# A change to a kernel

A Trainium2 kernel in raw Bass. Each change is traced through the code before it is run; then its result is given, and at the end why.

## The inputs

From the reference program:

~~~python
D_MODEL = 1024
BATCH = 1
SEQ = 512
DEPTH = 1
D_LRU = 1024
LRU_HEADS = 16
LRU_HEAD_DIM = D_LRU // LRU_HEADS
CONV_WIDTH = 4
LRU_C = 8.0
D_POOL = 512
POOL_WINDOWS = (2, 4, 8, 16)
POOL_GROUPS = len(POOL_WINDOWS)
POOL_GROUP_DIM = D_POOL // POOL_GROUPS
D_IN = 2 * D_LRU + D_POOL + 2 * D_MODEL
N_GROUPS = 4
EXPERTS_PER_GROUP = 8
N_EXPERTS = N_GROUPS * EXPERTS_PER_GROUP
TOP_K_EXPERT = 2
D_EXPERT = 512
EXPERT_BLOCK = 256
PLE_DIM = 256
EPS = 1e-6
kernel_name = "hybrid_rglru_pool_hmoe_ple"
_drawn_inputs = setup_inputs
def setup_inputs(seed: int = 0) -> dict:
    key = jax.random.key(seed)
    ks = jax.random.split(key, 32)
    L, D = DEPTH, D_MODEL
    nrm = lambda k, shape, scale: jax.random.normal(k, shape, jnp.float32) * scale
    a_lo, a_hi = 0.9 ** (1.0 / LRU_C), 0.999 ** (1.0 / LRU_C)
    a0 = jax.random.uniform(ks[9], (L, D_LRU), jnp.float32, a_lo, a_hi)
    return {
        "x": nrm(ks[0], (BATCH, SEQ, D), 1.0),
        "p": nrm(ks[1], (DEPTH, BATCH, SEQ, PLE_DIM), 1.0),
        "norm_mix_g": 1.0 + nrm(ks[2], (L, D), 0.05),
        "w_in": nrm(ks[3], (L, D, D_IN), D ** -0.5),
        "conv_w": nrm(ks[4], (L, CONV_WIDTH, D_LRU), CONV_WIDTH ** -0.5),
        "conv_b": nrm(ks[5], (L, D_LRU), 0.02),
        "w_rg": nrm(ks[6], (L, LRU_HEADS, LRU_HEAD_DIM, LRU_HEAD_DIM), LRU_HEAD_DIM ** -0.5),
        "b_rg": nrm(ks[7], (L, D_LRU), 0.02),
        "w_ig": nrm(ks[8], (L, LRU_HEADS, LRU_HEAD_DIM, LRU_HEAD_DIM), LRU_HEAD_DIM ** -0.5),
        "b_ig": nrm(ks[10], (L, D_LRU), 0.02),
        "lru_lambda": jnp.log(a0) - jnp.log1p(-a0),
        "w_pool": nrm(ks[11], (L, POOL_GROUPS, POOL_GROUP_DIM, POOL_GROUP_DIM), POOL_GROUP_DIM ** -0.5),
        "pool_scale": 1.0 + nrm(ks[12], (L, D_POOL), 0.05),
        "w_up_a": nrm(ks[13], (L, D_LRU, D), D_LRU ** -0.5),
        "w_up_b": nrm(ks[14], (L, D_POOL, D), D_POOL ** -0.5),
        "w_out": nrm(ks[15], (L, D, D), D ** -0.5),
        "norm_ffn_g": 1.0 + nrm(ks[16], (L, D), 0.05),
        "w_router_group": nrm(ks[17], (L, D, N_GROUPS), D ** -0.5),
        "b_router_group": nrm(ks[18], (L, N_GROUPS), 0.01),
        "w_router_expert": nrm(ks[19], (L, D, N_EXPERTS), D ** -0.5),
        "b_router_expert": nrm(ks[20], (L, N_EXPERTS), 0.01),
        "w_gate_e": nrm(ks[21], (L, N_EXPERTS, D, D_EXPERT), D ** -0.5),
        "w_up_e": nrm(ks[22], (L, N_EXPERTS, D, D_EXPERT), D ** -0.5),
        "w_down_e": nrm(ks[23], (L, N_EXPERTS, D_EXPERT, D), D_EXPERT ** -0.5),
        "norm_ple_g": 1.0 + nrm(ks[24], (L, D), 0.05),
        "w_ple": nrm(ks[25], (L, PLE_DIM, D), PLE_DIM ** -0.5),
        "w_ple_gate": nrm(ks[26], (L, D, D), D ** -0.5),
        "final_norm_g": 1.0 + nrm(ks[27], (D,), 0.05),
    }
def setup_inputs(seed=0):
    import zlib
    import numpy as np
    out = dict(_drawn_inputs(seed))
    spreads = {}
    factors = {'b_rg': 23.68,
     'b_ig': 17.827,
     'b_router_group': 3.137,
     'b_router_expert': 3.835,
     'norm_ple_g': 6.846}
    for name, (base, spread) in spreads.items():
        noise = np.random.default_rng([zlib.crc32(name.encode()), seed]).standard_normal(out[name].shape)
        drawn = base * np.exp(spread * noise) if base else spread * noise
        out[name] = __import__('jax').numpy.asarray(drawn.astype(out[name].dtype))
    for name, factor in factors.items():
        out[name] = (out[name] * factor).astype(out[name].dtype)
    return out
~~~

## The kernel

This version passes the check below. Parts that the changes do not touch are left out, as marked.

~~~python
from contextlib import ExitStack
import concourse.bass as bass
from concourse import mybir
ALU = mybir.AluOpType
ACT = mybir.ActivationFunctionType
AX = mybir.AxisListType
F32 = mybir.dt.float32
F32R = mybir.dt.float32r
BF16 = mybir.dt.bfloat16
I32 = mybir.dt.int32
U32 = mybir.dt.uint32
P = 128
EPS = 1e-6
LRU_C = 8.0
WINDOWS = (2, 4, 8, 16)
GELU_CUBIC = 0.044715
GELU_SCALE = 1.5957691216057308
SLOTS = 8
SLOT = 4096
C = 64
UNROLL = 8
BIG = 1e30
def build(nc, x, p, norm_mix_g, w_in, conv_w, conv_b, w_rg, b_rg, w_ig, b_ig, lru_lambda, w_pool, pool_scale,
          w_up_a, w_up_b, w_out, norm_ffn_g, w_router_group, b_router_group, w_router_expert, b_router_expert,
          w_gate_e, w_up_e, w_down_e, norm_ple_g, w_ple, w_ple_gate, final_norm_g, out):
    _, S, D = x.shape
    TT = S // P
    KD = D // P
    NX = conv_w.shape[2] // P
    NB = w_up_b.shape[1] // P
    NG = b_router_group.shape[1]
    NE = b_router_expert.shape[1]
    PG = NE // NG
    FE = w_gate_e.shape[3]
    KF = FE // P
    KP = p.shape[3] // P
    NL = NG + NE
    HALF = D // 2
    FAR = 4096
# ... lines 40 to 44 left out
    FIRST_MERGE = 5
    FIRST_OUT = len(blocks) - 2
# ... lines 47 to 49 left out
    for n, (kind, first, _) in enumerate(blocks):
# ... lines 51 to 55 left out
    y_rows = nc.dram_tensor("expert_rows", [2 * S, D], F32, kind="Internal").ap()
    y_halves = y_rows.rearrange("r (h d) -> (r h) d", h=2)
    ctx = ExitStack()
    with ctx:
        def sb(name, shape, dt=F32):
            return ctx.enter_context(nc.sbuf_tensor(name, shape, dt))
        def sem(name):
            return ctx.enter_context(nc.semaphore(name))
        def sb_twin(name, words):
            offset = -(-nc.sbuf_base // 32) * 32
            return sb(name, [P, words]), [
                nc.alloc_sbuf_tensor_at(f"{name}_rounded{w // SLOT}", [P, min(SLOT, words - w)], F32R, offset=offset + 4 * w)
                for w in range(0, words, SLOT)]
        PAD = WINDOWS[-1]
        W = PAD + S
        ring_words, slot_r = sb_twin("ring", SLOTS * SLOT)
        ring = ring_words[:, :].rearrange("p (s w) -> p s w", s=SLOTS)
        r1, (r1_r,) = sb_twin("r1", KD * S)
        r2, (r2_r,) = sb_twin("r2", KD * S)
        r3, (r3_r,) = sb_twin("r3", KD * S)
        r4, (r4_r,) = sb_twin("r4", NB * W)
        gain = sb("gain", [P, D])
        junk = sb("junk", [P, D])
        h1 = r1[:, :].rearrange("p (i d) -> p i d", i=TT)
        xin = r2[:, :].rearrange("p (i d) -> p i d", i=TT)
        ha = r2[:, :].rearrange("p (c t) -> p c t", c=NX)
        u2 = r2[:, :].rearrange("p (i d) -> p i d", i=TT)
# ... lines 83 to 96 left out
        uT_high = r1_r[:, :].rearrange("p (k t) -> p k t", k=KD)
        uT_low = slot_r[0][:, :].rearrange("p (k t) -> p k t", k=KD)
# ... lines 99 to 103 left out
        merged_low = r3_r[:, :].rearrange("p (k t) -> p k t", k=KD)
        def block_half(slot, h):
            return slot.rearrange("p (k f) -> p k f", k=KD)[:, 4 * h:4 * h + 4, :]
        def high_half(n, h):
            return block_half(slot_r[1 + 2 * (n % 2)][:, :], h)
        def whole_half(n, h):
            return block_half(ring[:, 2 + 2 * (n % 2), :], h)
        def low_half(n, h):
            return block_half(slot_r[2 + 2 * (n % 2)][:, :], h)
        def gate_a(j):
            return (junk, gain)[j % 4 // 2][:, (j % 2) * S:(j % 2 + 1) * S]
# ... lines 115 to 117 left out
        def r3_part(n):
            nonlocal o
            o += n
            return r3[:, o - n:o]
# ... lines 122 to 128 left out
        NV = 8 * NX + NB
# ... lines 130 to 136 left out
        before = sb("before", [P, P], BF16)
# ... lines 138 to 144 left out
        rstd = sb("rstd", [P, 4 * TT])
# ... lines 146 to 162 left out
        bank = [ctx.enter_context(nc.psum_tensor(f"bank{b}", [P, 512], F32)) for b in range(8)]
# ... lines 164 to 167 left out
        gain_in = sem("gain_in")
        slot_full = [sem(f"slot_full{s}") for s in range(SLOTS)]
# ... lines 170 to 179 left out
        norm_done = sem("norm_done")
# ... lines 181 to 183 left out
        ut_ready = sem("ut_ready")
# ... lines 185 to 187 left out
        ut_low = sem("ut_low")
# ... lines 189 to 248 left out
        ple_psum = sem("ple_psum")
        ple_ready = sem("ple_ready")
        h2_ready = sem("h2_ready")
        pg_psum = sem("pg_psum")
        pg_sig = sem("pg_sig")
        h3_ready = sem("h3_ready")
        stored = sem("stored")
        def slots_at(m):
            return 16 * (m // SLOTS + 1)
        bank_read = {"xa": conv_done, "xb": xb_copied, "ya": ya_used, "ga": gate_a_ready, "ua": up_a_used,
                     "gb": gate_b_ready, "ub": up_b_used, "out": h1_ready}
        def split_high(act, n, h):
            act.wait_ge(half_in[n % 2][h], 16 * sum(1 for m, g in halves if m <= n and m % 2 == n % 2 and g == h))
            nc.scalar.activation(high_half(n, h), whole_half(n, h), ACT.Copy).then_inc(high_ready, 1)
        def split_low(eng, api, n, h):
            eng.wait_ge(high_ready, halves.index((n, h)) + 1)
            api.tensor_tensor(low_half(n, h), whole_half(n, h), high_half(n, h),
                              ALU.subtract).then_inc(low_ready[low_engine[n, h]], 1)
        def lows_at(n, h):
            at = [x for x in halves if low_engine[x] == low_engine[n, h]]
            return low_ready[low_engine[n, h]], at.index((n, h)) + 1
        def wslot(n, k):
            return ring[:, n % SLOTS, :].rearrange("p (k f) -> p k f", k=k)
        T_PLE = 0
        T_PG = T_PLE + 1
        s0 = T_PLE % SLOTS
        wple = ring[:, s0, 0:KP * D].rearrange("p (k n) -> p k n", k=KP)
        p_rows = ring[:, s0, KP * D:KP * D + TT * KP * P].rearrange("p (i n) -> p i n", i=TT)
        pT = ring[:, s0, KP * D + TT * KP * P:KP * D + 2 * TT * KP * P].rearrange("p (k t) -> p k t", k=KP)
        y_back = ring[:, (s0 + 3) % SLOTS:(s0 + 3) % SLOTS + 2, :].rearrange("p s (i k d) -> p (s i) k d", i=2, k=2)
        ple = ring[:, (s0 + 5) % SLOTS, :].rearrange("p (i d) -> p i d", i=TT)
        u3T = ring[:, (s0 + 6) % SLOTS, :].rearrange("p (k t) -> p k t", k=KD)
        u3 = u2
        fin = ring[:, (s0 + 7) % SLOTS, :].rearrange("p (i d) -> p i d", i=TT)
        psig = r3[:, 0:2 * HALF].rearrange("p (b d) -> p b d", b=2)
        block = ctx.enter_context(nc.Block())
        @block.sync
        def _(sp):
            for i in range(TT):
                sp.dma_start(xin[:, i, :], x[0, i * P:(i + 1) * P, :]).then_inc(x_in[i], 16)
            def dense(w, k0, cols):
                return w[0].rearrange("(k p) n -> p k n", p=P)[:, k0:k0 + 4, cols:cols + 512]
            def small_loads():
# ... lines 292 to 298 left out
                for w, src in enumerate((w_rg, w_ig)):
                    for odd in range(2):
                        sp.dma_start(diag[64 * odd:64 * odd + 64, :, w, 64 * odd:64 * odd + 64],
                                     src[0].rearrange("(c two) i j -> two i c j", two=2)[odd]).then_inc(lru_in, 16)
                sp.dma_start(wpool, w_pool[0].rearrange("g i j -> i g j")).then_inc(lru_in, 16)
                sp.dma_start(wrt[:, :, 0:NG], w_router_group[0].rearrange("(k p) n -> p k n", p=P)).then_inc(lru_in, 16)
                sp.dma_start(wrt[:, :, NG:NL], w_router_expert[0].rearrange("(k p) n -> p k n", p=P)).then_inc(lru_in, 16)
                sp.dma_start(brt[:, 0:NG], b_router_group[0].partition_broadcast(P)).then_inc(lru_in, 16)
                sp.dma_start(brt[:, NG:NL], b_router_expert[0].partition_broadcast(P)).then_inc(lru_in, 16)
            for n, h in halves:
# ... lines 309 to 319 left out
            def load_expert(m, e):
                n, k, w = m, (KD, KD, KF)[m % 3], (w_gate_e, w_up_e, w_down_e)[m % 3]
                src = w[0, e].rearrange("(k p) n -> p k n", p=P) if isinstance(e, int) else \
                    w[0, bass.ds(e, 1)].rearrange("o (k p) n -> p (o k) n", p=P)
                sp.dma_start(wslot(n, k), src).then_inc(slot_full[n % SLOTS], 16)
# ... lines 325 to 333 left out
            with sp.Fori(0, rounds) as r:
                with sp.Fori(0, NE // UNROLL) as g:
# ... lines 336 to 338 left out
                    def wait_expert_read(m):
                        q = m - SLOTS
                        sp.wait_ge((gate_psum, gate_up_psum, y_psum)[q % 3], n0 + (q // 3 + 1))
# ... lines 342 to 348 left out
                    with sp.Else():
                        wait_expert_read(3 * UNROLL)
                        sp.dma_start(wple, w_ple[0].rearrange("(k p) n -> p k n", p=P)).then_inc(slot_full[s0], 16)
                        sp.dma_start(p_rows, p[0, 0].rearrange("(i p) n -> p i n", p=P)).then_inc(slot_full[s0], 16)
                        wg = w_ple_gate[0].rearrange("(k p) n -> p k n", p=P)
                        for h in range(2):
                            wait_expert_read(3 * UNROLL + 1 + h)
                            sp.dma_start(wslot(T_PG + h, KD), wg[:, :, h * HALF:(h + 1) * HALF]).then_inc(
                                slot_full[(T_PG + h) % SLOTS], 16)
            sp.wait_ge(row_free, rounds * NE + 4)
            for i in range(TT):
                for k in range(2):
                    sp.dma_start(y_back[:, i, k, :], y_rows[k * S + i * P:k * S + (i + 1) * P, :]).then_inc(y_in[i], 16)
            for i in range(TT):
                sp.wait_ge(norm_done, 3 * TT + i + 1)
                sp.dma_start(out[0, i * P:(i + 1) * P, :], fin[:, i, :]).then_inc(stored, 16)
            sp.wait_ge(stored, 16 * TT)
        @block.gpsimd
        def _(pool):
            steps = 0
            def after(ins):
                nonlocal steps
                steps += 1
                ins.then_inc(pool_step, 1)
                pool.wait_ge(pool_step, steps)
            nc.gpsimd.memset(eps[:, :], EPS).then_inc(const_ready, 1)
            nc.gpsimd.memset(ident[:, :], 0.0).then_inc(pool_step, 1)
            nc.gpsimd.memset(before[:, :], 1.0).then_inc(pool_step, 1)
            steps = 2
            pool.wait_ge(pool_step, 2)
            nc.gpsimd.affine_select(out=ident[:, :], in_=ident[:, :], compare_op=ALU.not_equal, fill=1.0, base=0,
                                    pattern=[[-1, P]], channel_multiplier=1).then_inc(const_ready, 1)
            nc.gpsimd.memset(diag[:, :, :, :], 0.0).then_inc(zero_ready, 1)
            nc.gpsimd.affine_select(out=before[:, :], in_=before[:, :], compare_op=ALU.is_gt, fill=0.0, base=0,
                                    pattern=[[1, P]], channel_multiplier=-1).then_inc(const_ready, 1)
            nc.gpsimd.memset(ones[:, :], 1.0).then_inc(const_ready, 1)
            nc.gpsimd.iota(iota[:, :], pattern=[[1, C]], base=0, channel_multiplier=0,
                           allow_small_or_imprecise_dtypes=True).then_inc(const_ready, 1)
# ... lines 387 to 396 left out
            def low(n):
                for h in range(2):
                    if low_engine[n, h] == "pool":
                        split_low(pool, nc.gpsimd, n, h)
# ... lines 401 to 420 left out
            low(5)
            pool.wait_ge(rounds_ready, 1)
            rounds = pool.value_load(rounds_i[0:1, 0:1], min_val=1, max_val=S // C)
            pool.sem_inc(row_free, 4)
            last_row = pool.to_reg(4 * S - 1)
            def release_row(n0, m):
                pool.wait_ge(scattered[m % 4], n0 * 4 + 16 * (m // 4 + 1))
                pool.sem_inc(row_free, 1)
            with pool.Fori(0, rounds) as r:
                with pool.Fori(0, NE // UNROLL) as g:
                    n0 = pool.snap((r * (NE // UNROLL) + g) * UNROLL)
                    for m in range(UNROLL):
                        pool.wait_ge(y_stored, n0 + (m + 2))
                        pool.sem_inc(rows_taken, 1)
                        nc.gpsimd.indirect_dma_start(
# ... lines 436 to 439 left out
                            release_row(n0, m - 2)
                    for m in (UNROLL - 2, UNROLL - 1):
                        release_row(n0, m)
        @block.scalar
        def _(act):
            steps = 0
            def after(ins):
                nonlocal steps
                steps += 1
                ins.then_inc(act_chain, 1)
                act.wait_ge(act_chain, steps)
            act.dma_start(gain[:, :], norm_mix_g[0].partition_broadcast(P)).then_inc(gain_in, 16)
            def norm(q, src):
                after(nc.scalar.activation(junk[:, :], src, ACT.Square, accum_out=ssq[:, q:q + 1]))
                nc.scalar.activation(std[:, q:q + 1], ssq[:, q:q + 1], ACT.Sqrt, bias=eps[:, 0:1],
                                     scale=1.0 / D).then_inc(std_done, 1)
            def copy_transposed(q, dst, banks):
                i, h = q // 2, q % 2
                act.wait_ge(ut_psum, q + 1)
                dst_k = dst[:, 4 * h:4 * h + 4, (i % TT) * P:(i % TT + 1) * P]
                nc.scalar.activation(dst_k, bank[banks[q % 4]][:, :].rearrange("p (k t) -> p k t", k=4),
                                     ACT.Copy).then_inc(ut_ready, 1)
            act.wait_ge(const_ready, 1)
            for i in range(TT):
# ... lines 464 to 477 left out
            def conv_tap(c):
                t = position["xa", c]
                act.wait_ge(tile_done, t + 1)
                if c >= 4:
                    act.wait_ge(gates_psum, c - 3)
                    act.wait_ge(scan_done, c - 3)
                nc.scalar.activation(xc[:, c % 4, :], bank[t % 4][:, :], ACT.Identity, bias=col(4, c),
                                     scale=tap(3, c)).then_inc(conv_base, 1)
            def lru_gates(c):
                b = c % 2
                act.wait_ge(gates_psum, c + 1)
                if c >= 2:
                    act.wait_ge(scan_done, c - 1)
                after(nc.scalar.activation(lru_t[:, b, :], bank[4 + 2 * b][:, :], ACT.Sigmoid, bias=col(5, c)))
                nc.scalar.activation(lru_i[:, b, :], bank[5 + 2 * b][:, :], ACT.Sigmoid, bias=col(6, c)).then_inc(i_ready, 1)
                nc.scalar.activation(lru_t[:, b, :], lru_t[:, b, :], ACT.Tanh, scale=decay[:, c:c + 1]).then_inc(tanh_ready, 1)
                act.wait_ge(tanh_ready, c + 1)
                act.wait_ge(sqrt_free, c + 1)
                nc.scalar.activation(lru_t[:, b, :], lru_t[:, b, :], ACT.Sqrt, scale=-4.0).then_inc(sqrt_ready, 1)
            def pool_copy(g):
                t = position["xb", g]
                act.wait_ge(tile_done, t + 1)
                nc.scalar.activation(xbp[:, g, PAD:W], bank[t % 4][:, :], ACT.Copy).then_inc(xb_copied, 1)
            def gelu(c):
                t = position["ya", c]
                b = c % 2
                act.wait_ge(tile_done, t + 1)
                if c >= 2:
                    act.wait_ge(ya_used, c - 1)
                nc.scalar.activation(gel[:, b, :], bank[t % 4][:, :], ACT.Square).then_inc(sq_ready, 1)
                act.wait_ge(garg_ready, c + 1)
                nc.scalar.activation(gel[:, b, :], gel[:, b, :], ACT.Sigmoid, scale=GELU_SCALE).then_inc(gsig_ready, 1)
            def ha_split(c):
                act.wait_ge(ha_ready, c + 1)
                nc.scalar.activation(ha_high[:, c, :], ha[:, c, :], ACT.Copy).then_inc(ha_high_ready, 1)
            def pool_scaled(g):
                act.wait_ge(mixed, g + 1)
                nc.scalar.activation(hb_high[:, g, :], bank[4 + g][:, :], ACT.Copy,
                                     scale=prm[:, 8 * NX + g:8 * NX + g + 1]).then_inc(hb_ready, 1)
            def merge_gate(kind, j):
                t = position[kind, j]
                act.wait_ge(tile_done, t + 1)
                if kind == "gb":
                    nc.scalar.activation(merged[:, j, :], bank[t % 4][:, :], ACT.Sigmoid).then_inc(gate_b_ready, 1)
                else:
                    if j >= 4:
                        act.wait_ge(merged_sum, j - 3)
                    nc.scalar.activation(gate_a(j), bank[t % 4][:, :], ACT.Sigmoid).then_inc(gate_a_ready, 1)
            def merged_split(j):
                act.wait_ge(merged_sum, j + 1)
                nc.scalar.activation(merged_high[:, j, :], merged[:, j, :], ACT.Copy).then_inc(merged_high_ready, 1)
            for t, (kind, c) in enumerate(tiles):
# ... lines 530 to 548 left out
                if t >= 2 and tiles[t - 2][0] == "xa":
                    lru_gates(tiles[t - 2][1])
            act.dma_start(gain[:, :], norm_ffn_g[0].partition_broadcast(P)).then_inc(gain_in, 16)
            for i in range(TT):
                act.wait_ge(h1_ready, TT + i + 1)
# ... lines 554 to 560 left out
            nc.scalar.activation(g4[:, 3, :, :], g4[:, 0, :, :], ACT.Exp).then_inc(gexp_ready, 1)
            act.wait_ge(ediff_ready, 1)
            nc.scalar.activation(t4[:, 7, :], t4[:, 6, :], ACT.Exp).then_inc(eexp_ready, 1)
            act.wait_ge(rounds_ready, 1)
            rounds = act.value_load(rounds_i[0:1, 0:1], min_val=1, max_val=S // C)
            def copy_rows(n):
                act.wait_ge(xrow_psum, n)
                nc.scalar.activation(xrow, bank[0][:, :], ACT.Copy).then_inc(xrow_ready, 1)
            def copy_xT(b, n):
                act.wait_ge(xT_psum, n)
                nc.scalar.activation(xT[:, b, :, :].rearrange("p (h j) c -> p j h c", h=2),
                                     bank[4][:, :].rearrange("p (j h c) -> p j h c", j=4, h=2), ACT.Copy).then_inc(xT_ready, 1)
            copy_rows(1)
            copy_xT(0, 1)
# ... lines 575 to 580 left out
                        nc.scalar.activation(sig, bank[2][:, 0:FE // 2], ACT.Sigmoid).then_inc(sig_ready, 1)
                        copy_rows(n0 + (m + 2))
                        copy_xT(1 - b, n0 + (m + 2))
            for i in range(TT):
                for h in range(2):
                    q = 2 * i + h
                    act.wait_ge(ple_psum, q + 1)
                    nc.scalar.activation(ple[:, i, h * HALF:(h + 1) * HALF], bank[q % 4][:, :], ACT.Copy).then_inc(ple_ready, 1)
            act.dma_start(gain[:, :], norm_ple_g[0].partition_broadcast(P)).then_inc(gain_in, 16)
            for i in range(TT):
                act.wait_ge(h2_ready, i + 1)
                norm(2 * TT + i, h1[:, i, :])
                if i >= 1:
                    copy_transposed(2 * (2 * TT + i - 1), u3T, (4, 5, 6, 7))
                    copy_transposed(2 * (2 * TT + i - 1) + 1, u3T, (4, 5, 6, 7))
            copy_transposed(6 * TT - 2, u3T, (4, 5, 6, 7))
            copy_transposed(6 * TT - 1, u3T, (4, 5, 6, 7))
            act.wait_ge(norm_done, 3 * TT)
            act.dma_start(gain[:, :], final_norm_g.partition_broadcast(P)).then_inc(gain_in, 16)
            for i in range(TT):
                for h in range(2):
                    q = 2 * i + h
                    act.wait_ge(pg_psum, q + 1)
                    if q >= 2:
                        act.wait_ge(h3_ready, q - 1)
                    nc.scalar.activation(psig[:, q % 2, :], bank[q % 4][:, :], ACT.Sigmoid).then_inc(pg_sig, 1)
                act.wait_ge(h3_ready, 2 * i + 2)
                norm(3 * TT + i, h1[:, i, :])
        @block.vector
        def _(dve):
            v = nc.vector
            steps = 0
            def after(ins):
                nonlocal steps
                steps += 1
                ins.then_inc(dve_chain, 1)
                dve.wait_ge(dve_chain, steps)
            def normalise(q, src, dst):
                dve.wait_ge(std_done, q + 1)
                after(v.reciprocal(rstd[:, q:q + 1], std[:, q:q + 1]))
                v.scalar_tensor_tensor(out=dst, in0=src, scalar=rstd[:, q:q + 1], in1=gain[:, :], op0=ALU.mult,
                                       op1=ALU.mult).then_inc(norm_done, 1)
            def uT_split(q):
                i, h = q // 2, q % 2
                dve.wait_ge(ut_ready, q + 1)
                part = slice(4 * h, 4 * h + 4), slice(i * P, (i + 1) * P)
                v.tensor_tensor(uT_low[:, part[0], part[1]], bank[4 + q % 4][:, :].rearrange("p (k t) -> p k t", k=4),
                                uT_high[:, part[0], part[1]], ALU.subtract).then_inc(ut_low, 1)
            dve.wait_ge(gain_in, 16)
            for i in range(TT):
                normalise(i, xin[:, i, :], xin[:, i, :])
# ... lines 632 to 659 left out
            def conv(c):
                t = position["xa", c]
                z, y = bank[t % 4], xc[:, c % 4, :]
                dve.wait_ge(conv_base, c + 1)
                for d in (1, 2, 3):
                    ins = v.scalar_tensor_tensor(out=y[:, d:S], in0=z[:, 0:S - d], scalar=tap(3 - d, c), in1=y[:, d:S],
                                                 op0=ALU.mult, op1=ALU.add)
                    if d < 3:
                        after(ins)
                    else:
                        ins.then_inc(conv_done, 1)
# ... lines 671 to 683 left out
            def gelu(c):
                t, b = position["ya", c], c % 2
                y, w = bank[t % 4], gel[:, b, :]
                dve.wait_ge(sq_ready, c + 1)
                after(v.tensor_scalar(w, w, GELU_CUBIC, 1.0, ALU.mult, ALU.add))
                v.tensor_tensor(w, w, y[:, :], ALU.mult).then_inc(garg_ready, 1)
                dve.wait_ge(gsig_ready, c + 1)
                v.tensor_tensor(w, w, y[:, :], ALU.mult).then_inc(ya_used, 1)
                dve.wait_ge(ya_used, c + 1)
                dve.wait_ge(scan_done, c + 1)
                v.tensor_tensor(ha[:, c, :], ha[:, c, :], w, ALU.mult).then_inc(ha_ready, 1)
            def ha_split(c):
                dve.wait_ge(ha_high_ready, c + 1)
                v.tensor_tensor(ha_low[:, c, :], ha[:, c, :], ha_high[:, c, :], ALU.subtract).then_inc(ha_low_ready, 1)
            def pool_split(g):
                dve.wait_ge(hb_ready, g + 1)
                v.scalar_tensor_tensor(out=hb_low[:, g, :], in0=bank[4 + g][:, :],
                                       scalar=prm[:, 8 * NX + g:8 * NX + g + 1], in1=hb_high[:, g, :], op0=ALU.mult,
                                       op1=ALU.subtract).then_inc(hb_low_ready, 1)
            def merge_up(kind, j):
                t = position[kind, j]
                dve.wait_ge(tile_done, t + 1)
                if kind == "ub":
                    dve.wait_ge(gate_b_ready, j + 1)
                    v.tensor_tensor(merged[:, j, :], merged[:, j, :], bank[t % 4][:, :], ALU.mult).then_inc(up_b_used, 1)
                else:
                    dve.wait_ge(gate_a_ready, j + 1)
                    v.tensor_tensor(gate_a(j), gate_a(j), bank[t % 4][:, :], ALU.mult).then_inc(up_a_used, 1)
                    dve.wait_ge(up_a_used, j + 1)
                    v.tensor_tensor(merged[:, j, :], merged[:, j, :], gate_a(j), ALU.add).then_inc(merged_sum, 1)
            def merged_split(j):
                dve.wait_ge(merged_high_ready, j + 1)
                v.tensor_tensor(merged_low[:, j, :], merged[:, j, :], merged_high[:, j, :],
                                ALU.subtract).then_inc(merged_low_ready, 1)
            def residual(q):
                t, h, i = position["out", q], q // TT, q % TT
                dve.wait_ge(tile_done, t + 1)
                dve.wait_ge(x_back[i], 16)
                res = h1[:, i, h * HALF:(h + 1) * HALF]
                v.tensor_tensor(res, res, bank[t % 4][:, :], ALU.add).then_inc(h1_ready, 1)
# ... lines 724 to 750 left out
            def bc(ap, n):
                return ap.unsqueeze(2).to_broadcast([P, ap.shape[1], n])
            def first_max(scores, n, best, index, cands, onehot):
                after(v.tensor_reduce(best, scores, AX.X, ALU.max))
                after(v.tensor_tensor(cands, scores, bc(best, n), ALU.is_equal))
                after(v.scalar_tensor_tensor(out=cands, in0=cands, scalar=-float(C),
                                             in1=iota[:, 0:n].unsqueeze(1).to_broadcast([P, TT, n]),
                                             op0=ALU.mult, op1=ALU.add))
                after(v.tensor_reduce(index, cands, AX.X, ALU.min))
                after(v.tensor_tensor(onehot, cands, bc(index, n), ALU.is_equal))
# ... lines 761 to 801 left out
            def make_pick(b, e):
                where = place[:, e, :] if isinstance(e, int) else place[:, bass.ds(e, 1), :].rearrange("p o i -> p (o i)")
                v.tensor_tensor(pick[:, b, :, :], iota[:, :].unsqueeze(1).to_broadcast([P, TT, C]), bc(where, C),
                                ALU.is_equal).then_inc(pick_ready, 1)
            def make_info(b, e):
                src = info[:, e, :, :] if isinstance(e, int) else \
                    info[:, bass.ds(e, 1), :, :].rearrange("p o i c -> p (o i) c")
                v.tensor_copy(pinfo[:, b, :, :], src).then_inc(pick_ready, 1)
            def take_info(at):
                v.tensor_scalar(row_i[:, at:at + 1], bank[1][:, 0:1], row_base[:, 0:1], None, ALU.add).then_inc(info_ready, 1)
                v.tensor_copy(gate_c[:, at:at + 1], bank[1][:, 1:2]).then_inc(info_ready, 1)
# ... lines 813 to 843 left out
            dve.wait_ge(pT_psum, 1)
            for k in range(KP):
                v.tensor_copy(pT[:, k, :], bank[4 + k][:, :]).then_inc(pT_ready, 1)
            for i in range(TT):
                dve.wait_ge(y_in[i], 32)
                after(v.tensor_tensor(y_back[:, i, 0, :], y_back[:, i, 0, :], y_back[:, i, 1, :], ALU.add))
                v.tensor_tensor(h1[:, i, :], h1[:, i, :], y_back[:, i, 0, :], ALU.add).then_inc(h2_ready, 1)
            dve.wait_ge(gain_in, 48)
            for i in range(TT):
                normalise(2 * TT + i, h1[:, i, :], u3[:, i, :])
            dve.wait_ge(h2_ready, TT)
            dve.wait_ge(ple_ready, 2 * TT)
            for i in range(TT):
                for h in range(2):
                    q = 2 * i + h
                    cols = slice(h * HALF, (h + 1) * HALF)
                    dve.wait_ge(pg_sig, q + 1)
                    after(v.tensor_tensor(psig[:, q % 2, :], psig[:, q % 2, :], ple[:, i, cols], ALU.mult))
                    v.tensor_tensor(h1[:, i, cols], h1[:, i, cols], psig[:, q % 2, :], ALU.add).then_inc(h3_ready, 1)
                dve.wait_ge(gain_in, 64)
                dve.wait_ge(h3_ready, 2 * i + 2)
                normalise(3 * TT + i, h1[:, i, :], fin[:, i, :])
        @block.tensor
        def _(pe):
            def mm(*a, **k):
                return nc.tensor.matmul(*a, **k)
            pe.wait_ge(const_ready, 2)
            def transpose_rows(q, src, banks):
                i, h = q // 2, q % 2
                if h == 0:
                    pe.wait_ge(norm_done, i + 1)
                if q % (2 * TT) >= 4:
                    pe.wait_ge(ut_low if q < 2 * TT else ut_ready, q - 3)
                for k in range(4):
                    ins = nc.tensor.transpose(bank[banks[q % 4]][:, k * P:(k + 1) * P],
                                              src[:, i % TT, (4 * h + k) * P:(4 * h + k + 1) * P], ident[:, :])
                ins.then_inc(ut_psum, 1)
# ... lines 881 to 883 left out
            nc.tensor.transpose(bank[0][:, 0:NV], vecs[0:NV, :], ident[0:NV, 0:NV]).then_inc(vec_psum, 1)
            pe.wait_ge(ut_low, 2 * TT)
            def lru_gates(c):
                pe.wait_ge(conv_done, c + 1)
                if c >= 2:
                    pe.wait_ge(i_ready, c - 1)
                if c == 0:
                    pe.wait_ge(lru_in, 16 * 9)
                for w in range(2):
                    ins = mm(bank[4 + 2 * (c % 2) + w][:, :], diag[:, c, w, :], xc[:, c % 4, :], start=True, stop=True)
                ins.then_inc(gates_psum, 1)
            def mix(g):
                pe.wait_ge(pooled, g + 1)
                if g % 2 == 0:
                    pe.wait_ge(i_ready, NX - 1 + g // 2)
                mm(bank[4 + g][:, :], wpool[:, g, :], xbp[:, g, PAD:W], start=True, stop=True).then_inc(mixed, 1)
            moving = {"xa": (uT_high, uT_low), "xb": (uT_high, uT_low), "ya": (uT_high, uT_low), "ga": (uT_high, uT_low), "gb": (uT_high, uT_low),
                      "ua": (ha_high, ha_low), "ub": (hb_high, hb_low)}
            for t, (kind, c) in enumerate(tiles):
# ... lines 903 to 927 left out
                    for p_, (still, stream) in enumerate(passes):
                        ins = mm(dst, still, stream, start=(k == 0 and p_ == 0), stop=(k == k_tiles - 1 and p_ == 2))
                ins.then_inc(tile_done, 1)
                if kind == "out" and c > TT:
                    transpose_rows(2 * (c - 1), u2, (4, 5, 6, 7))
                    transpose_rows(2 * (c - 1) + 1, u2, (4, 5, 6, 7))
                if t >= 2 and tiles[t - 2][0] == "xa":
                    lru_gates(tiles[t - 2][1])
                if t // 4 == FIRST_MERGE - 1 and t % 4 >= 2:
                    mix(2 * (t % 4) - 4)
                    mix(2 * (t % 4) - 3)
            pe.wait_ge(h1_ready, 2 * TT)
            def logits(i):
                pe.wait_ge(ut_ready, 2 * (TT + i + 1))
                for k in range(KD):
                    ins = mm(bank[0][:, i * 64:i * 64 + NL], u2T[:, k, i * P:(i + 1) * P], wrt[:, k, :],
                             start=(k == 0), stop=(k == KD - 1))
                return ins
            for i in range(TT - 1):
                logits(i)
            transpose_rows(4 * TT - 2, u2, (4, 5, 6, 7))
            transpose_rows(4 * TT - 1, u2, (4, 5, 6, 7))
            logits(TT - 1).then_inc(logits_psum, 1)
            pe.wait_ge(routed_ready, 1)
            pe.wait_ge(const_ready, 8)
# ... lines 953 to 960 left out
            def gather(b):
                for i in range(TT):
                    for h in range(2):
                        ins = mm(bank[0][h * C:(h + 1) * C, :], pick[:, b, i, :], u2[:, i, h * HALF:(h + 1) * HALF],
                                 start=(i == 0), stop=(i == TT - 1))
                ins.then_inc(xrow_psum, 1)
            def gather_info(b):
                for i in range(TT):
                    for h in range(2):
                        ins = mm(bank[1][h * C:(h + 1) * C, 0:2], pick[:, b, i, :], pinfo[:, b, i, :],
                                 start=(i == 0), stop=(i == TT - 1))
                ins.then_inc(info_psum, 1)
            def transpose_x():
                for j in range(4):
                    ins = nc.tensor.transpose(bank[4][:, j * P:(j + 1) * P], xrow[:, j * P:(j + 1) * P], ident[:, :])
                ins.then_inc(xT_psum, 1)
# ... lines 977 to 1020 left out
            last = pe.snap(rounds * (16 * 3 * NE // SLOTS))
            pe.wait_ge(y_stored, rounds * NE + 1)
            pe.wait_ge(xT_ready, rounds * NE + 1)
            pe.wait_ge(info_ready, rounds * (2 * NE) + 2)
            pe.wait_ge(slot_full[s0], last + slots_at(T_PLE) + 16)
            for i in range(TT):
                for k in range(KP):
# ... lines 1028 to 1030 left out
            for i in range(TT):
                for h in range(2):
                    q = 2 * i + h
                    if q >= 4:
                        pe.wait_ge(ple_ready, q - 3)
                    for k in range(KP):
                        ins = mm(bank[q % 4][:, :], pT[:, k, i * P:(i + 1) * P], wple[:, k, h * HALF:(h + 1) * HALF],
                                 start=(k == 0), stop=(k == KP - 1))
                    ins.then_inc(ple_psum, 1)
            pe.wait_ge(ple_ready, 2 * TT)
            def ple_gate(i):
                pe.wait_ge(ut_ready, 2 * (2 * TT + i + 1))
                for h in range(2):
                    q = 2 * i + h
                    n = T_PG + h
                    if i == 0:
                        pe.wait_ge(slot_full[n % SLOTS], last + slots_at(n))
                    if q >= 4:
                        pe.wait_ge(pg_sig, q - 3)
                    for k in range(KD):
                        ins = mm(bank[q % 4][:, :], u3T[:, k, i * P:(i + 1) * P], wslot(n, KD)[:, k, :],
                                 start=(k == 0), stop=(k == KD - 1))
                    ins.then_inc(pg_psum, 1)
            for i in range(TT):
                transpose_rows(2 * (2 * TT + i), u3, (4, 5, 6, 7))
                transpose_rows(2 * (2 * TT + i) + 1, u3, (4, 5, 6, 7))
                if i >= 1:
                    ple_gate(i - 1)
            ple_gate(TT - 1)
_INS = ["x", "p", "norm_mix_g", "w_in", "conv_w", "conv_b", "w_rg", "b_rg", "w_ig", "b_ig", "lru_lambda", "w_pool",
        "pool_scale", "w_up_a", "w_up_b", "w_out", "norm_ffn_g", "w_router_group", "b_router_group", "w_router_expert",
        "b_router_expert", "w_gate_e", "w_up_e", "w_down_e", "norm_ple_g", "w_ple", "w_ple_gate", "final_norm_g"]
_OUTS = [((1, 512, 1024), "float32")]
def kernel(**inputs):
# ... lines 1065 to 1070 left out
    for name in _INS:
        a = _np.ascontiguousarray(inputs[name])
        arrays[f"in_{name}_dram"] = a
        args.append(nc.dram_tensor(f"in_{name}_dram", a.shape, _mybir.dt.from_np(a.dtype), kind="ExternalInput").ap())
    for i, (shape, dtype) in enumerate(_OUTS):
        dt = _mybir.dt.from_np(_np.dtype(dtype))
        args.append(nc.dram_tensor(f"out_{i}_dram", shape, dt, kind="ExternalOutput").ap())
# ... lines 1078 to 1082 left out
~~~

## The check

Each version is built for the chip and then run in the instruction-level simulator with its race detector on. The run must end, and the outputs must be finite and agree with the reference within bounds. A version can fail by a data race, a semaphore race, a deadlock, NaN or inf, wrong values, a read of memory that it has not written, or a refusal by the build. The simulator fills memory that was never written with NaN and refuses most reads of bytes that still belong to an earlier tile.

## Change 1, to the kernel above

~~~diff
--- before.py
+++ after.py
@@ -249,6 +249,9 @@
         ple_psum = sem("ple_psum")
         ple_ready = sem("ple_ready")
         h2_ready = sem("h2_ready")
+        pg_high_ready = sem("pg_high_ready")
+        pg_low_ready = [sem(f"pg_low_ready{h}") for h in range(2)]
+        final_gain_in = sem("final_gain_in")
         pg_psum = sem("pg_psum")
         pg_sig = sem("pg_sig")
         h3_ready = sem("h3_ready")
@@ -264,6 +267,10 @@
             eng.wait_ge(high_ready, halves.index((n, h)) + 1)
             api.tensor_tensor(low_half(n, h), whole_half(n, h), high_half(n, h),
                               ALU.subtract).then_inc(low_ready[low_engine[n, h]], 1)
+        def gate_low(eng, api, h):
+            eng.wait_ge(pg_high_ready, h + 1)
+            api.tensor_tensor(gate_part("low", h), gate_part("whole", h), gate_part("high", h),
+                              ALU.subtract).then_inc(pg_low_ready[h], 1)
         def lows_at(n, h):
             at = [x for x in halves if low_engine[x] == low_engine[n, h]]
             return low_ready[low_engine[n, h]], at.index((n, h)) + 1
@@ -275,12 +282,16 @@
         wple = ring[:, s0, 0:KP * D].rearrange("p (k n) -> p k n", k=KP)
         p_rows = ring[:, s0, KP * D:KP * D + TT * KP * P].rearrange("p (i n) -> p i n", i=TT)
         pT = ring[:, s0, KP * D + TT * KP * P:KP * D + 2 * TT * KP * P].rearrange("p (k t) -> p k t", k=KP)
-        y_back = ring[:, (s0 + 3) % SLOTS:(s0 + 3) % SLOTS + 2, :].rearrange("p s (i k d) -> p (s i) k d", i=2, k=2)
-        ple = ring[:, (s0 + 5) % SLOTS, :].rearrange("p (i d) -> p i d", i=TT)
-        u3T = ring[:, (s0 + 6) % SLOTS, :].rearrange("p (k t) -> p k t", k=KD)
+        y_back = ring[:, 5:7, :].rearrange("p s (i k d) -> p (s i) k d", i=2, k=2)
+        ple = ring[:, 7, :].rearrange("p (i d) -> p i d", i=TT)
         u3 = u2
-        fin = ring[:, (s0 + 7) % SLOTS, :].rearrange("p (i d) -> p i d", i=TT)
-        psig = r3[:, 0:2 * HALF].rearrange("p (b d) -> p b d", b=2)
+        u3T_high = slot_r[0][:, :].rearrange("p (k t) -> p k t", k=KD)
+        u3T_low = merged_low
+        psig = r4[:, 0:2 * HALF].rearrange("p (b d) -> p b d", b=2)
+        final_gain = r4[:, 2 * HALF:4 * HALF]
+        def gate_part(kind, h):
+            of = {"whole": ring[:, T_PG + h, :], "low": slot_r[T_PG + h][:, :], "high": slot_r[T_PG + 2 + h][:, :]}[kind]
+            return of.rearrange("p (k f) -> p k f", k=KD)
         block = ctx.enter_context(nc.Block())
         @block.sync
         def _(sp):
@@ -359,9 +370,10 @@
             for i in range(TT):
                 for k in range(2):
                     sp.dma_start(y_back[:, i, k, :], y_rows[k * S + i * P:k * S + (i + 1) * P, :]).then_inc(y_in[i], 16)
+            sp.dma_start(final_gain, final_norm_g.partition_broadcast(P)).then_inc(final_gain_in, 16)
             for i in range(TT):
                 sp.wait_ge(norm_done, 3 * TT + i + 1)
-                sp.dma_start(out[0, i * P:(i + 1) * P, :], fin[:, i, :]).then_inc(stored, 16)
+                sp.dma_start(out[0, i * P:(i + 1) * P, :], u3[:, i, :]).then_inc(stored, 16)
             sp.wait_ge(stored, 16 * TT)
         @block.gpsimd
         def _(pool):
@@ -440,6 +452,7 @@
                             release_row(n0, m - 2)
                     for m in (UNROLL - 2, UNROLL - 1):
                         release_row(n0, m)
+            gate_low(pool, nc.gpsimd, 1)
         @block.scalar
         def _(act):
             steps = 0
@@ -561,6 +574,8 @@
             nc.scalar.activation(g4[:, 3, :, :], g4[:, 0, :, :], ACT.Exp).then_inc(gexp_ready, 1)
             act.wait_ge(ediff_ready, 1)
             nc.scalar.activation(t4[:, 7, :], t4[:, 6, :], ACT.Exp).then_inc(eexp_ready, 1)
+            act.wait_ge(norm_done, 2 * TT)
+            act.dma_start(gain[:, :], norm_ple_g[0].partition_broadcast(P)).then_inc(gain_in, 16)
             act.wait_ge(rounds_ready, 1)
             rounds = act.value_load(rounds_i[0:1, 0:1], min_val=1, max_val=S // C)
             def copy_rows(n):
@@ -581,22 +596,27 @@
                         nc.scalar.activation(sig, bank[2][:, 0:FE // 2], ACT.Sigmoid).then_inc(sig_ready, 1)
                         copy_rows(n0 + (m + 2))
                         copy_xT(1 - b, n0 + (m + 2))
-            for i in range(TT):
-                for h in range(2):
-                    q = 2 * i + h
-                    act.wait_ge(ple_psum, q + 1)
-                    nc.scalar.activation(ple[:, i, h * HALF:(h + 1) * HALF], bank[q % 4][:, :], ACT.Copy).then_inc(ple_ready, 1)
-            act.dma_start(gain[:, :], norm_ple_g[0].partition_broadcast(P)).then_inc(gain_in, 16)
+            last = act.snap(rounds * (16 * 3 * NE // SLOTS))
+            for h in range(2):
+                act.wait_ge(slot_full[T_PG + h], last + slots_at(T_PG + h))
+                nc.scalar.activation(gate_part("high", h), gate_part("whole", h), ACT.Copy).then_inc(pg_high_ready, 1)
+            def copy_ple(q):
+                act.wait_ge(ple_psum, q + 1)
+                nc.scalar.activation(ple[:, q // 2, (q % 2) * HALF:(q % 2 + 1) * HALF], bank[q % 4][:, :],
+                                     ACT.Copy).then_inc(ple_ready, 1)
+            for q in range(2 * TT - 2):
+                copy_ple(q)
             for i in range(TT):
                 act.wait_ge(h2_ready, i + 1)
                 norm(2 * TT + i, h1[:, i, :])
-                if i >= 1:
-                    copy_transposed(2 * (2 * TT + i - 1), u3T, (4, 5, 6, 7))
-                    copy_transposed(2 * (2 * TT + i - 1) + 1, u3T, (4, 5, 6, 7))
-            copy_transposed(6 * TT - 2, u3T, (4, 5, 6, 7))
-            copy_transposed(6 * TT - 1, u3T, (4, 5, 6, 7))
-            act.wait_ge(norm_done, 3 * TT)
-            act.dma_start(gain[:, :], final_norm_g.partition_broadcast(P)).then_inc(gain_in, 16)
+                if i == 0:
+                    copy_ple(2 * TT - 2)
+                    copy_ple(2 * TT - 1)
+                else:
+                    copy_transposed(2 * (2 * TT + i - 1), u3T_high, (4, 5, 6, 7))
+                    copy_transposed(2 * (2 * TT + i - 1) + 1, u3T_high, (4, 5, 6, 7))
+            copy_transposed(6 * TT - 2, u3T_high, (4, 5, 6, 7))
+            copy_transposed(6 * TT - 1, u3T_high, (4, 5, 6, 7))
             for i in range(TT):
                 for h in range(2):
                     q = 2 * i + h
@@ -615,17 +635,17 @@
                 steps += 1
                 ins.then_inc(dve_chain, 1)
                 dve.wait_ge(dve_chain, steps)
-            def normalise(q, src, dst):
+            def normalise(q, src, dst, by=gain[:, :]):
                 dve.wait_ge(std_done, q + 1)
                 after(v.reciprocal(rstd[:, q:q + 1], std[:, q:q + 1]))
-                v.scalar_tensor_tensor(out=dst, in0=src, scalar=rstd[:, q:q + 1], in1=gain[:, :], op0=ALU.mult,
+                v.scalar_tensor_tensor(out=dst, in0=src, scalar=rstd[:, q:q + 1], in1=by, op0=ALU.mult,
                                        op1=ALU.mult).then_inc(norm_done, 1)
-            def uT_split(q):
-                i, h = q // 2, q % 2
+            def uT_split(q, high=uT_high, low=uT_low):
+                i, h = q // 2 % TT, q % 2
                 dve.wait_ge(ut_ready, q + 1)
                 part = slice(4 * h, 4 * h + 4), slice(i * P, (i + 1) * P)
-                v.tensor_tensor(uT_low[:, part[0], part[1]], bank[4 + q % 4][:, :].rearrange("p (k t) -> p k t", k=4),
-                                uT_high[:, part[0], part[1]], ALU.subtract).then_inc(ut_low, 1)
+                v.tensor_tensor(low[:, part[0], part[1]], bank[4 + q % 4][:, :].rearrange("p (k t) -> p k t", k=4),
+                                high[:, part[0], part[1]], ALU.subtract).then_inc(ut_low, 1)
             dve.wait_ge(gain_in, 16)
             for i in range(TT):
                 normalise(i, xin[:, i, :], xin[:, i, :])
@@ -844,15 +864,25 @@
             dve.wait_ge(pT_psum, 1)
             for k in range(KP):
                 v.tensor_copy(pT[:, k, :], bank[4 + k][:, :]).then_inc(pT_ready, 1)
-            for i in range(TT):
+            gate_low(dve, v, 0)
+            def add_experts(i):
                 dve.wait_ge(y_in[i], 32)
                 after(v.tensor_tensor(y_back[:, i, 0, :], y_back[:, i, 0, :], y_back[:, i, 1, :], ALU.add))
                 v.tensor_tensor(h1[:, i, :], h1[:, i, :], y_back[:, i, 0, :], ALU.add).then_inc(h2_ready, 1)
+            add_experts(0)
             dve.wait_ge(gain_in, 48)
             for i in range(TT):
+                if i + 1 < TT:
+                    add_experts(i + 1)
                 normalise(2 * TT + i, h1[:, i, :], u3[:, i, :])
+                if i >= 1:
+                    uT_split(2 * (2 * TT + i - 1), u3T_high, u3T_low)
+                    uT_split(2 * (2 * TT + i - 1) + 1, u3T_high, u3T_low)
+            uT_split(6 * TT - 2, u3T_high, u3T_low)
+            uT_split(6 * TT - 1, u3T_high, u3T_low)
             dve.wait_ge(h2_ready, TT)
             dve.wait_ge(ple_ready, 2 * TT)
+            dve.wait_ge(final_gain_in, 16)
             for i in range(TT):
                 for h in range(2):
                     q = 2 * i + h
@@ -860,9 +890,8 @@
                     dve.wait_ge(pg_sig, q + 1)
                     after(v.tensor_tensor(psig[:, q % 2, :], psig[:, q % 2, :], ple[:, i, cols], ALU.mult))
                     v.tensor_tensor(h1[:, i, cols], h1[:, i, cols], psig[:, q % 2, :], ALU.add).then_inc(h3_ready, 1)
-                dve.wait_ge(gain_in, 64)
                 dve.wait_ge(h3_ready, 2 * i + 2)
-                normalise(3 * TT + i, h1[:, i, :], fin[:, i, :])
+                normalise(3 * TT + i, h1[:, i, :], u3[:, i, :], final_gain)
         @block.tensor
         def _(pe):
             def mm(*a, **k):
@@ -873,7 +902,8 @@
                 if h == 0:
                     pe.wait_ge(norm_done, i + 1)
                 if q % (2 * TT) >= 4:
-                    pe.wait_ge(ut_low if q < 2 * TT else ut_ready, q - 3)
+                    norm_ = q // (2 * TT)
+                    pe.wait_ge(*((ut_low, q - 3), (ut_ready, q - 3), (ut_low, q - 2 * TT - 3))[norm_])
                 for k in range(4):
                     ins = nc.tensor.transpose(bank[banks[q % 4]][:, k * P:(k + 1) * P],
                                               src[:, i % TT, (4 * h + k) * P:(4 * h + k + 1) * P], ident[:, :])
@@ -928,9 +958,9 @@
                     for p_, (still, stream) in enumerate(passes):
                         ins = mm(dst, still, stream, start=(k == 0 and p_ == 0), stop=(k == k_tiles - 1 and p_ == 2))
                 ins.then_inc(tile_done, 1)
-                if kind == "out" and c > TT:
-                    transpose_rows(2 * (c - 1), u2, (4, 5, 6, 7))
-                    transpose_rows(2 * (c - 1) + 1, u2, (4, 5, 6, 7))
+                if kind == "out" and c > TT + 1:
+                    transpose_rows(2 * (c - 2), u2, (4, 5, 6, 7))
+                    transpose_rows(2 * (c - 2) + 1, u2, (4, 5, 6, 7))
                 if t >= 2 and tiles[t - 2][0] == "xa":
                     lru_gates(tiles[t - 2][1])
                 if t // 4 == FIRST_MERGE - 1 and t % 4 >= 2:
@@ -943,8 +973,11 @@
                     ins = mm(bank[0][:, i * 64:i * 64 + NL], u2T[:, k, i * P:(i + 1) * P], wrt[:, k, :],
                              start=(k == 0), stop=(k == KD - 1))
                 return ins
-            for i in range(TT - 1):
-                logits(i)
+            logits(0)
+            logits(1)
+            transpose_rows(4 * TT - 4, u2, (4, 5, 6, 7))
+            transpose_rows(4 * TT - 3, u2, (4, 5, 6, 7))
+            logits(2)
             transpose_rows(4 * TT - 2, u2, (4, 5, 6, 7))
             transpose_rows(4 * TT - 1, u2, (4, 5, 6, 7))
             logits(TT - 1).then_inc(logits_psum, 1)
@@ -1038,25 +1071,25 @@
                                  start=(k == 0), stop=(k == KP - 1))
                     ins.then_inc(ple_psum, 1)
             pe.wait_ge(ple_ready, 2 * TT)
-            def ple_gate(i):
-                pe.wait_ge(ut_ready, 2 * (2 * TT + i + 1))
-                for h in range(2):
-                    q = 2 * i + h
-                    n = T_PG + h
-                    if i == 0:
-                        pe.wait_ge(slot_full[n % SLOTS], last + slots_at(n))
-                    if q >= 4:
-                        pe.wait_ge(pg_sig, q - 3)
-                    for k in range(KD):
-                        ins = mm(bank[q % 4][:, :], u3T[:, k, i * P:(i + 1) * P], wslot(n, KD)[:, k, :],
-                                 start=(k == 0), stop=(k == KD - 1))
-                    ins.then_inc(pg_psum, 1)
-            for i in range(TT):
-                transpose_rows(2 * (2 * TT + i), u3, (4, 5, 6, 7))
-                transpose_rows(2 * (2 * TT + i) + 1, u3, (4, 5, 6, 7))
-                if i >= 1:
-                    ple_gate(i - 1)
-            ple_gate(TT - 1)
+            def ple_gate(i, h):
+                q = 2 * i + h
+                pe.wait_ge(ut_low, 2 * (TT + i + 1))
+                if i == 0:
+                    pe.wait_ge(pg_low_ready[h], 1)
+                if q >= 4:
+                    pe.wait_ge(pg_sig, q - 3)
+                cols = slice(i * P, (i + 1) * P)
+                for k in range(KD):
+                    wh, wl = gate_part("high", h)[:, k, :], gate_part("low", h)[:, k, :]
+                    for p_, (still, stream) in enumerate(((u3T_high, wh), (u3T_high, wl), (u3T_low, wh))):
+                        ins = mm(bank[q % 4][:, :], still[:, k, cols], stream, start=(k == 0 and p_ == 0),
+                                 stop=(k == KD - 1 and p_ == 2))
+                ins.then_inc(pg_psum, 1)
+            for q in range(2 * TT):
+                if q < TT:
+                    transpose_rows(2 * (2 * TT + q), u3, (4, 5, 6, 7))
+                    transpose_rows(2 * (2 * TT + q) + 1, u3, (4, 5, 6, 7))
+                ple_gate(q // 2, q % 2)
 _INS = ["x", "p", "norm_mix_g", "w_in", "conv_w", "conv_b", "w_rg", "b_rg", "w_ig", "b_ig", "lru_lambda", "w_pool",
         "pool_scale", "w_up_a", "w_up_b", "w_out", "norm_ffn_g", "w_router_group", "b_router_group", "w_router_expert",
         "b_router_expert", "w_gate_e", "w_up_e", "w_down_e", "norm_ple_g", "w_ple", "w_ple_gate", "final_norm_g"]
~~~

### Trace

1. The hunks, in order.
 - Semaphores added: `pg_high_ready`, `pg_low_ready[0..1]`, `final_gain_in`.
 - `gate_low` added: low = whole - high over `gate_part`.
 - Ring views: `y_back` moves from slots 3,4 to 5,6; `ple` from 5 to 7; `u3T` (slot 6) becomes `u3T_high` in slot 0 plus `u3T_low` in r3; `fin` (slot 7) becomes `u3`; `psig` goes to r4[0:1024]; `final_gain` is r4[1024:2048]; gate wholes and lows are slots 1,2, highs slots 3,4.
 - SP: final gain DMA added; output now stored from `u3`.
 - Pool: `gate_low(...,1)` after its loop.
 - ACT: `norm_ple_g` load moved before the expert loop; two high copies; `copy_ple` interleaved with the norms; final gain load removed.
 - DVE: `normalise` takes `by`; `uT_split` is generalised; `add_experts` is interleaved; `gain_in` 64 removed.
 - PE: wait choice in `transpose_rows`; second-norm transposes delayed by one tile; `ple_gate` in three passes.

2. Shapes and bounds. TT=4, KD=8, KP=2, HALF=512. r4 holds 4*528 = 2112 words and `final_gain` ends at 2048. `u3T_high` is 8*512 = 4096 words, exactly a slot. `y_back` 5:7 is two slots. No SBUF tensor is added. `gate_part` is defined after `gate_low` but before any call, so the closure resolves.

3. Does `u3T_high` overwrite live bytes in slot 0? There `wple` takes words 0..2047, `p_rows` 2048..3071, `pT` 3072..4095, all read for the ple product. ACT writes `u3T_high` only in `copy_transposed(16...)` after `act.wait_ge(ut_psum, q + 1)`. PE issues transpose 16 after `pe.wait_ge(ple_ready, 2 * TT)`, behind all eight ple matmul groups. The Trainium skill's TensorE page says matmuls start and complete in program order, so the reads are over.

4. Gate weights. ACT waits `slot_full[1] >= last + 16`, then `slot_full[2] >= last + 16`. These are the values the old PE code used for n=1 and n=2, since slots_at(1) = slots_at(2) = 16. The view `(k f)` with k=8 equals `wslot(n, KD)`. The low is written in place over the whole by one elementwise instruction, after `pg_high_ready` 1 (DVE) or 2 (Pool). ACT's read of that slot is counted in the same increment, so nothing still reads it. PE waits `pg_low_ready[h]`, one semaphore per half, so Pool and DVE increments cannot stand in for each other.

5. Are slots 3 and 4 free when ACT writes highs there? In the last group, loads 18, 19, 20 are expert 6's gate, up and down in slots 2, 3, 4. ACT gets there after `copy_xT(1 - b, n0 + (m + 2))` at m=7, which waits for the transpose of the prefetch made during expert 7. That is behind expert 6's up on PE. Expert 6's down product lies before it too if PE finishes expert 6 first; that loop is left out (kernel lines 977 to 1020), so this order is not visible. The load order gate, up, down and the single xT prefetch agree with it. No printed line contradicts it.

6. Slots 5,6 held expert 7's gate and up, slot 7 its down. The `y_back` DMA follows `sp.wait_ge(row_free, rounds * NE + 4)`, met after all scatters, each of which follows `y_stored`. `ple` is written after `ple_psum`, behind every expert matmul. Both moves are ordered.

7. Can `u3T_low` in r3 destroy expert data? DVE's first write there is `uT_split(16)`, after `ut_ready` 17. That chains to ACT past its loop and PE past its gathers, and DVE has passed `y_in[0]` and `y_in[1]` at 32, which follow all scatters. `psig` left r3 for r4, so the products do not overlap. The r3 and r4 part lists are left out. `final_gain` in r4 is issued after all `row_free` releases; a reader in r4 outside that chain would be a race, but none is printed. `psig` is first written after `pg_psum` 1, later still.

8. Early gain load. Its last readers are `normalise(4..7)`, and ACT waits `norm_done` 8 before the DMA. The value becomes 48 and DVE waits 48 before `normalise(8)`. The 64 wait is gone with its increment, replaced by `final_gain_in` 16. No printed line uses `gain` in the expert phase.

9. Counts of `ut_low`. The first norm leaves 8. Splits 16..23 make 9..16. For transpose q=20 the value is q-8-3 = 9, meaning split 16 has read bank 4. q=23 waits 12, meaning split 19 has read bank 7. `ple_gate(0,·)` waits 10 and `ple_gate(3,·)` waits 16: both halves of each token block. The split index `q // 2 % TT` gives 0 for q=16 and 3 for q=23. DVE reads a bank only after `ut_ready`, so ACT and DVE do not meet in it; PE rewrites it after `ut_low`.

10. Could the interleaving deadlock? DVE: add0, add1, normalise 8, add2, normalise 9, splits 16,17, add3, normalise 10, splits 18,19, normalise 11, splits 20..23. ACT: ple 0..5, norm 8, ple 6,7, norm 9, copies 16,17, norm 10, copies 18,19, norm 11, copies 20..23.
 - ACT norm 8 needs only add0. Normalise 8 gives `norm_done` 9; ple 6,7 bring `ple_ready` to 8; PE transposes 16,17.
 - ACT copies them after norm 9; DVE reaches splits after normalise 9. `ut_low` 10 frees `ple_gate(0,0)`, then transposes 18,19 on `norm_done` 10.
 - Norm 10 needs `h2_ready` 3 (add2, earlier). Norm 11 needs 4 (add3, after splits 16,17). Transposes 20,21 need `ut_low` 9,10; 22,23 need 11,12 and `norm_done` 12.
 - The last: `ple_gate(2,0)` needs `ut_low` 14 and `pg_sig` 1; ACT reaches its sigmoid loop after copy 23. Every wait has an earlier producer.
 - Pool's and DVE's lows depend on the highs, which ACT issues before the ple copies.

11. Second-norm transposes. c=6 issues 8,9; c=7 issues 10,11; 12,13 follow `logits(1)`; 14,15 follow `logits(2)`. All eight remain, once each. `logits(1)` needs `ut_ready` 12 (q=11); q=12 needs 9; q=14 needs 11. `logits(2)` needs 14, just supplied. Part of ACT's loop (554 to 560) is left out, but these later transposes need only earlier norms. `logits(0)` and `logits(1)` write bank 0 after `h1_ready` 8, so no residual read is pending there.

12. `u3` as output. `normalise(12 + i)` writes r2 row i after DVE has waited `ut_ready` 24, so PE's transposes of it have completed. SP stores on `norm_done` 13..16. The early `normalise(8)` write over `u2` follows `std_done` 9, which follows `ple_psum` 6, behind every gather.

13. Operands. Highs are ACT copies into the F32R twins; lows have F32R outputs; both matmul operands are F32R in all three passes, and the product left out is low times low, which is tiny. The split takes one PSUM input, within the PSUM page's limit for VectorE; Pool touches SBUF only. Each `ple_gate` accumulation starts at k=0 pass 0, one group per bank; q>=4 waits `pg_sig`.

14. Weighing. Nothing printed fails. The riskiest access is ACT's high copy into slot 4 over expert 6's down weights, closed by the `xT_psum` wait in `copy_xT` subject to the unseen PE loop; next is unseen expert-phase use of `gain` or r4. The forecast is a pass.

Verdict before the run: it passes the check (chance of passing: 80 in 100).

### Result

The version passed the check.

## Why change 1 passed

A near version deadlocked:

~~~text
DeadlockException: Deadlock detected!
simulate(): machine quiescent with 51 timeline(s) still parked — deadlock:
  core 0 I-1041: parked on SemWait { wait: SyncWait { sync_type: semaphore, id: 132, ant_name: Some("ut_psum"), wait_mode: sem_ge_imm, wait_value: Some(23), wait_reg: None }, receive_overhead_ns: 8 }
  core 0 I-1993: parked on SemWait { wait: SyncWait { sync_type: semaphore, id: 133, ant_name: Some("ut_ready"), wait_mode: sem_ge_imm, wait_value: Some(23), wait_reg: None }, receive_overhead_ns: 7 }
[cut]
~~~

From that version to this one:

~~~diff
--- before.py
+++ after.py
@@ -1086,13 +1086,9 @@
                                  stop=(k == KD - 1 and p_ == 2))
                 ins.then_inc(pg_psum, 1)
-            for i in range(TT):
-                if i >= 1:
-                    ple_gate(i - 1, 0)
-                transpose_rows(2 * (2 * TT + i), u3, (4, 5, 6, 7))
-                transpose_rows(2 * (2 * TT + i) + 1, u3, (4, 5, 6, 7))
-                if i >= 1:
-                    ple_gate(i - 1, 1)
-            ple_gate(TT - 1, 0)
-            ple_gate(TT - 1, 1)
+            for q in range(2 * TT):
+                if q < TT:
+                    transpose_rows(2 * (2 * TT + q), u3, (4, 5, 6, 7))
+                    transpose_rows(2 * (2 * TT + q) + 1, u3, (4, 5, 6, 7))
+                ple_gate(q // 2, q % 2)
 _INS = ["x", "p", "norm_mix_g", "w_in", "conv_w", "conv_b", "w_rg", "b_rg", "w_ig", "b_ig", "lru_lambda", "w_pool",
         "pool_scale", "w_up_a", "w_up_b", "w_out", "norm_ffn_g", "w_router_group", "b_router_group", "w_router_expert",
~~~

The tightest place is a cycle between two queues. `ple_gate` holds PE at `if q >= 4:` with `pe.wait_ge(pg_sig, q - 3)`, so `ple_gate(2, 0)` needs `pg_sig` 1. ACT raises `pg_sig` only in its last loop, behind `copy_transposed(6 * TT - 2, ...)` and `copy_transposed(6 * TT - 1, ...)`, that is q = 22 and 23, which wait for `ut_psum` 23 and 24. Every transpose must therefore stand ahead of `ple_gate(2, 0)` on PE.

The passing loop does this: `if q < TT:` issues transposes 16,17, then 18,19, 20,21 and 22,23 in trips 0 to 3, and `ple_gate(2, 0)` comes in trip 4. The first four gate halves have no `pg_sig` wait, and transposes 22 and 23 need only `ut_low` 11 and 12 and `norm_done` 12, all produced without a sigmoid.

The near version called `ple_gate(i - 1, 0)` first. At i = 3 that was `ple_gate(2, 0)`, ahead of transposes 22 and 23. Its message fits: one wait on `ut_psum` 23 (copy 22 on ACT, by the code) and one on `ut_ready` 23 (split 22 on DVE). The PE wait on `pg_sig` is likely among the cut lines. The rule comes from the code: an engine's stream cannot pass its own unmet wait.

The trace in hindsight. The forecast was right. Step 10 decided it: it has "`ple_gate(2,0)` needs `ut_low` 14 and `pg_sig` 1; ACT reaches its sigmoid loop after copy 23", which are exactly the two ends of the cycle. It then closed with "Every wait has an earlier producer" and did not write out that transposes 22,23 come in trip 3 and `ple_gate(2,0)` in trip 4, the fact on which the close depends.

Steps 5, 7, 8 and 11 leaned on left-out lines: the PE expert loop, the r3 and r4 part lists, expert-phase use of `gain`, and ACT's second-norm loop. The pass settles these for the simulator, so far as its race detector sees. It does not settle them on a chip (not run).

To carry over. When matmul groups are interleaved with transposes on PE and a group waits on a signal that ACT raises only after its last transposed copy, check that every transpose is issued before the first group with that wait.
